# A change to a kernel

A Trainium2 kernel in raw Bass. Each change is traced through the code before it is run; then its result is given, and at the end why.

## The inputs

From the reference program:

~~~python
D_MODEL = 1024
BATCH = 1
SEQ = 256
DEPTH = 1
D_RNN = 1024
N_RNN_BLOCKS = 16
RNN_BLOCK = D_RNN // N_RNN_BLOCKS
CONV_WIDTH = 4
LRU_C = 8.0
N_HEADS = 16
N_KV_HEADS = 4
HEAD_DIM = 64
ROT_DIM = HEAD_DIM // 4
ROPE_THETA = 500000.0
N_IDX_HEADS = 8
IDX_DIM = 64
IDX_ROT_DIM = IDX_DIM // 4
TOPK_MAX = 256
Q_BLOCK = 128
D_FF = -(-8 * D_MODEL // (3 * 256)) * 256
EPS = 1e-6
IN_SPLITS = (D_RNN, D_RNN, N_HEADS * HEAD_DIM, N_KV_HEADS * HEAD_DIM, N_KV_HEADS * HEAD_DIM,
             N_IDX_HEADS * IDX_DIM, IDX_DIM, N_IDX_HEADS, D_MODEL, D_MODEL)
D_IN = sum(IN_SPLITS)
DEPTH_2 = 2
BLOCK_Q = 128
ROPE_THETA_2 = 10000.0
GRID_W = 64
D_FF_2 = 2816
N_EVEN = (DEPTH_2 + 1) // 2
N_ODD = DEPTH_2 // 2
GMLP_GROUPS = 8
GMLP_GROUP_DIM = 64
GMLP_CHUNK = 128
GMLP_WIDTH = GMLP_GROUPS * GMLP_GROUP_DIM
DIFF_HEADS = 4
DIFF_D = 64
DIFF_V = 2 * DIFF_D
MLA_HEADS = 8
MLA_Q_RANK = 256
MLA_KV_RANK = 128
MLA_NOPE = 64
MLA_ROPE = 32
MLA_V = 64
GQA_Q_HEADS = 8
GQA_KV_HEADS = 2
def setup_inputs(seed=0):
    out = dict(first_inputs(seed))
    for name, value in second_inputs(seed + 1).items():
        if name != "x":
            out[name + "_2"] = value
    return out
def setup_inputs(seed=0):
    import zlib
    import numpy as np
    out = dict(_drawn_inputs(seed))
    spreads = {}
    factors = {'rg_b_a': 8.0,
     'rg_b_x': 8.0,
     'ffn1_norm_2': 8.0,
     'ffn2_norm_2': 8.0,
     'ev_norm_2': 4.751,
     'ev_sgu_norm_2': 8.0,
     'ev_b_s_2': 8.0,
     'ev_q_norm_2': 8.0,
     'ev_k_norm_2': 8.0,
     'ev_lam_q1_2': 64.0,
     'ev_lam_k1_2': 64.0,
     'ev_lam_q2_2': 8.0,
     'ev_lam_k2_2': 6.014,
     'ev_sub_norm_2': 62.666,
     'od_norm_2': 8.0,
     'od_cq_norm_2': 29.805,
     'od_ckv_norm_2': 31.465,
     'od_mla_q_norm_2': 25.799,
     'od_mla_k_norm_2': 24.071,
     'od_gqa_q_norm_2': 31.326,
     'od_gqa_k_norm_2': 23.097}
    for name, (base, spread) in spreads.items():
        noise = np.random.default_rng([zlib.crc32(name.encode()), seed]).standard_normal(out[name].shape)
        drawn = base * np.exp(spread * noise) if base else spread * noise
        out[name] = __import__('jax').numpy.asarray(drawn.astype(out[name].dtype))
    for name, factor in factors.items():
        out[name] = (out[name] * factor).astype(out[name].dtype)
    return out
~~~

## The kernel

This version passes the check below. Parts that the changes do not touch are left out, as marked.

~~~python
from contextlib import ExitStack
from dataclasses import dataclass, field
import numpy as np
import concourse.bass as bass
from concourse import mybir
F32 = mybir.dt.float32
F32R = mybir.dt.float32r
BF16 = mybir.dt.bfloat16
I32 = mybir.dt.int32
ALU = mybir.AluOpType
ACT = mybir.ActivationFunctionType
AXX = mybir.AxisListType.X
S = 256
# ... lines 14 to 17 left out
NHL = 6
CHUNK = 1024
MASKED = -3.0e38
TAKEN = -3.3e38
BIG = 1.0e30
COLS = {}
ROWS = {}
ROPE = {"idx": (0, 8), "full": (16, 32), "mla": (80, 16), "axial": (112, 32)}
# ... lines 26 to 32 stand in the diff
        at += n
    COLS["n"] = at
    at = 0
    for name, n in (("ln_g", 64), ("ln_b", 64), ("sgu", 512),
                    ("dq", 64), ("dk", 64), ("lam", 256), ("sub", 128), ("mq", 96), ("mk", 96),
                    ("gq", 64), ("gk", 64)):
        ROWS[name] = (at, n)
        at += n
# ... lines 41 to 55 left out
    def up(self, name, key=None, by=1):
        self.count[name] += by
        if key is not None:
            self.value[(name, key)] = self.count[name]
        return self.sems[name], by
    def on(self, name, key):
        return self.sems[name], self.value[(name, key)] if self.counted else 1
# ... lines 63 to 71 left out
class Product:
    w: str
    c0: int
    n: int
    k_lo: int
    k_hi: int
    src: tuple
    banks: tuple
    features: bool = False
    wide: bool = False
# ... lines 82 to 87 stand in the diff
    spans: dict = field(default_factory=dict)
    passes: list = field(default_factory=list)
    free: dict = field(default_factory=dict)
    need: dict = field(default_factory=dict)
    def end(self, b):
        return [p for p in self.passes if p[1] == b][-1]
def build(nc, a, out):
    with ExitStack() as ctx:
        def sb(name, shape, dt=F32, c=ctx):
            return c.enter_context(nc.sbuf_tensor(name, shape, dt))
        RW = sb("RW", [128, ROWS["n"]])
# ... lines 99 to 104 stand in the diff
        RAW = [sb(f"RAW{i}", [128, CHUNK]) for i in range(NRAW)]
# ... lines 106 to 112 stand in the diff
            PGF = sb("PGF", [128, D], F32, c1)
            RSF = sb("RSF", [128, S], F32, c1)
        with ExitStack() as c1:
            AR = sb("AR", [128, 8, S], F32, c1)
            AG = sb("AG", [128, 8, S], F32, c1)
        with ExitStack() as c1:
            AT1 = sb("AT1h", [128, 8, S], F32R, c1), sb("AT1l", [128, 8, S], F32R, c1)
            QKI = sb("QKI", [128, 2, 1856], F32, c1)
# ... lines 121 to 124 left out
            T = sb("T", [128, 2, 2, 2, S], F32, c1)
# ... lines 126 to 133 left out
        with ExitStack() as c1:
# ... lines 135 to 139 left out
            WS = sb("WS", [128, 8, 128], F32, c1)
# ... lines 141 to 165 left out
        PX = ctx.enter_context(nc.psum_tensor("PX", [128, 8, 512], F32))
        PB = [PX[:, i, :] for i in range(8)]
        names = ["d_x0", "d_x1", "d_id", "d_co", "d_rp", "d_rw", "d_bd", "d_ws", "d_pg", "d_pf", "d_out", "hi",
                 "lo", "mm", "dve", "jk", "zero", "masked", "xsqv", "xn", "xt", "x_hi", "x_lo", "rs", "hT",
                 "f_right", "f_gate", "f_rs", "f_silu", "f_up", "f_mult", "f_hi", "f_lo", "xadd", "n_T", "n_hi", "n_lo", "b_m", "b_x", "b_T",
                 "b_hi", "b_lo", "lam", "lam_a", "evac", "ik", "ikT", "iqT", "iq", "isc", "relu", "iacc",
# ... lines 172 to 177 left out
        up, on, last = sg.up, sg.on, sg.last
        def col(name, t=0):
            i = COLS[name] + t
            return CO[:, i:i + 1]
# ... lines 182 to 189 left out
        stream = []
        A, B = (0, 1), (2, 3)
        LEAD, WO_BLOCKS, NG = 2, 0, 11
        def product(w, c0, n, src, banks, ks=(0, 8), blocks=0, lead=0, **more):
            p = Product(w, c0, n, ks[0], ks[1], src, banks, first=len(stream), blocks=blocks, lead=lead, **more)
            kt = min(8, CHUNK // n)
            for k in range(p.k_lo, p.k_hi, kt):
                p.spans[len(stream)] = (k, min(k + kt, p.k_hi))
                stream.append((w, k, min(kt, p.k_hi - k), c0, n))
            chunks = list(p.spans)
            nb = n // 128 if p.features and not p.wide else 2
            cut = len(chunks) - blocks
            p.passes = [(i, b) for b in range(nb) for i in chunks[:lead]]
# ... lines 203 to 210 stand in the diff
        XR0 = product("w_in", 0, 512, AT0, B, features=True)
        XR1 = product("w_in", 512, 512, AT0, A, features=True)
        GR0 = product("w_in", 1024, 512, AT0, B, features=True)
        GR1 = product("w_in", 1536, 512, AT0, A, features=True)
        GA0 = product("w_in", 4168, 512, AT0, B)
        GA1 = product("w_in", 4680, 512, AT0, A)
        GB0 = product("w_in", 5192, 512, AT0, B)
        GB1 = product("w_in", 5704, 512, AT0, A)
        RO = [product("w_rnn_out", c * 512, 512, AT1, (B, A)[c]) for c in range(2)]
        AO = [product("w_att_out", c * 512, 512, AT0, (B, A)[c]) for c in range(2)]
        WO = [product("w_o", c * 512, 512, AT1, (B, A)[c], blocks=(WO_BLOCKS, 4)[c]) for c in range(2)]
        def feed_forward(wgu, wd, banks, by_blocks, blocks_out):
            P, Q = banks
            groups = [product(wgu, 0, 512, AT0, P, blocks=4 if by_blocks else 0),
                      product(wgu, 512, 512, AT0, Q, lead=LEAD if by_blocks else 0)]
            for g in range(2, NG):
                groups.append(product(wgu, 512 * g, 512, AT0, (0, 1, 2, 3) if g % 2 else (4, 5, 6, 7), features=True,
                                      wide=True))
            down = [product(wd, 512 * c, 512, FT, (Q, P)[c], (0, 22), blocks=blocks_out if c else 0) for c in range(2)]
            return groups, down
        F = {0: feed_forward("ffn0_w_gu", "w_ffn_down", (B, A), True, 4),
             1: feed_forward("ffn1_w_gu_2", "ffn1_w_down_2", (A, B), True, 0)}
# ... lines 233 to 235 left out
        E = {n: product("ev_w_in_2", *COLUMNS[n], AT0, (B, A)[x % 2]) for x, n in enumerate(EVEN_ORDER)}
        EO = [product("ev_w_out_2", c * 512, 512, AT0, (A, B)[c], (0, 4), closes=False) for c in range(2)]
        EP = [product("ev_w_out_2", c * 512, 512, AT0, (A, B)[c], (4, 8), opens=False, blocks=2) for c in range(2)]
        F[2] = feed_forward("ffn2_w_gu_2", "ffn2_w_down_2", (B, A), True, 0)
        F[3] = feed_forward("ffn1_w_gu_2b", "ffn1_w_down_2b", (A, B), False, 0)
        O = {n: product("od_w_in_2", *COLUMNS[n], AT0, (B, A)[x % 2]) for x, n in enumerate(ODD_ORDER)}
        CKV = AT3[0][:, 2:3, :], AT3[1][:, 2:3, :]
        UKV = [product("od_w_ukv_2", c * 512, 512, CKV, (A, B)[c], (0, 1)) for c in range(2)]
        UQ = [product("od_w_uq_2", c0, n, AT3, (A, B)[c0 // 512], (0, 2)) for c0, n in ((0, 512), (512, 256))]
        OO = [product("od_w_out_2", c * 512, 512, AT0, (A, B)[c], (4, 8), closes=False, shift=4, blocks=2)
              for c in range(2)]
        OP = [product("od_w_out_2", c * 512, 512, AT0, (A, B)[c], (0, 4), opens=False, shift=4, blocks=2)
              for c in range(2)]
        F[4] = feed_forward("ffn2_w_gu_2b", "ffn2_w_down_2b", (B, A), True, 0)
        def load(e, i):
            w, k0, kt, c0, n = stream[i]
            if i >= NRAW:
                e.wait_ge(*on("lo", i - NRAW))
            src = a[w][k0 * 128:(k0 + kt) * 128, c0:c0 + n].rearrange("(t p) n -> p t n", p=128)
            dst = RAW[i % NRAW][:, 0:kt * n].rearrange("p (t n) -> p t n", t=kt)
            e.dma_start(dst, src).then_inc(*up(f"d_w{i % NRAW}", i, 16))
        final_pass = {}
        for _p in [IQ, IKW, KV, Q0, Q1, XR0, XR1, GR0, GR1, GA0, GA1, GB0, GB1, *RO, *AO, *WO, *E.values(),
                   *EO, *EP, *O.values(), *UKV, *UQ, *OO, *OP, *(x for f in F.values() for y in f for x in y)]:
            for _i, _b in _p.passes:
                final_pass[_i] = (_i, _b)
        def hi(e, i):
            if i < len(stream):
                m = stream[i][2] * stream[i][4]
                e.wait_ge(*on(f"d_w{i % NRAW}", i))
                if i >= NHL:
                    e.wait_ge(*on("mm", final_pass[i - NHL]))
                e.activation(WH[i % NHL][:, 0:m], RAW[i % NRAW][:, 0:m], ACT.Copy).then_inc(*up("hi", i))
        def lo(e, i):
            if i < len(stream):
                m = stream[i][2] * stream[i][4]
                e.wait_ge(*on("hi", i))
                e.tensor_tensor(WL[i % NHL][:, 0:m], RAW[i % NRAW][:, 0:m], WH[i % NHL][:, 0:m].bitcast(F32),
                                ALU.subtract).then_inc(*up("lo", i))
        def mm_wide(e, p, i, low):
            k0, k1 = p.spans[i]
            w = (WL if low else WH)[i % NHL]
            e.wait_ge(*(on("lo", i) if low else on("hi", i)))
            for t, bank in enumerate(p.banks):
                if i == p.first and not low:
                    for s, key in p.free.get(bank, ()):
                        e.wait_ge(*on(s, key))
                for k in range(k0, k1):
                    f = slice((k - k0) * p.n + t * 128, (k - k0) * p.n + t * 128 + 128)
                    if low:
                        ins = e.matmul(PB[bank][:, 0:S], w[:, f], p.src[0][:, k, :], start=False, stop=k == p.k_hi - 1,
                                       skip_group_check=True)
                    else:
                        ins = e.matmul(PB[bank].rearrange("p (h s) -> p h s", h=2), w[:, f], AT0B[:, :, k, :],
                                       start=k == p.k_lo, stop=False, skip_group_check=True)
            ins.then_inc(*up("mm", (i, low)))
        def mm(e, p, i, b):
            k0, k1 = p.spans[i]
# ... lines 294 to 301 left out
            ends = i == p.passes[-1][0] and p.closes
            def times(x, w, k, **kw):
                j = (k - k0) * p.n
                if p.features:
                    return e.matmul(o, w[:, j:j + p.n][:, f], p.src[x][:, k ^ p.shift, :], skip_group_check=True, **kw)
                return e.matmul(o, p.src[x][:, k ^ p.shift, f], w[:, j:j + p.n], **kw)
            e.wait_ge(*on("hi", i))
            if i == p.first and p.opens:
                for s, key in p.free.get(bank, ()):
                    e.wait_ge(*on(s, key))
            for k in range(k0, k1):
# ... lines 313 to 325 stand in the diff
                    ins = times(1, h, k, start=False, stop=ends and k == k1 - 1)
            ins.then_inc(*up("mm", (i, b)))
        def root(e, v, y, t, n, factor, name, key):
            c = (factor * 3 / 256) ** (1 / 15)
            bits = float(0x5F3759DF - 2 ** 31 - 130000 + round(float(np.log2(c)) * 2 ** 23))
            e.tensor_scalar(t.bitcast(I32), v.bitcast(I32), 1, None, ALU.logical_shift_right).then_inc(*up("dve"))
            e.wait_ge(*last("dve"))
# ... lines 333 to 348 left out
        def rstd(e, v, y, t, n, width, name, key, factor=1.0):
# ... lines 350 to 352 left out
        def cond_square(e, dst, src, total, key, scale=1.0):
            e.activation(dst, src, ACT.Square, scale=scale, accum_out=total).then_inc(*up("jk", key))
        def turned(e, bank, parts, name, key):
            for j, s in enumerate(parts):
                ins = e.transpose(PB[bank][0:s.shape[1], j * 128:j * 128 + 128], s, ID[:, :])
            ins.then_inc(*up(name, key))
# ... lines 359 to 361 left out
        def pe_in_turn(e, q):
            if q == 0:
                e.wait_ge(*on("d_id", "id"))
            e.wait_ge(*on(f"d_x{q}", "x"))
            turned(e, 4 + q, [X[:, b, t * 128:t * 128 + 128] for t in (2 * q, 2 * q + 1) for b in range(2)], "xt", q)
        wake = small(1)
        def act_wake(e):
            e.wait_ge(*on("zero", "ones"))
            e.activation(wake, ONES[:, 0:1], ACT.Exp).then_inc(*up("warm", "first"))
        def pe_wake(e, n):
            e.wait_ge(*on("zero", "ones"))
            for i in range(n):
# ... lines 374 to 391 stand in the diff
            e.wait_ge(*on(f"d_x{2 * c}", "x"))
            if c:
                e.wait_ge(*on("jk", ("in", 0)))
            cond_square(e, JK[:, 0, :], X[:, 0, c * 512:c * 512 + 512], ss_in[:, 2 * c:2 * c + 1], ("in", c))
        def dve_in_square(e, c):
            e.wait_ge(*on(f"d_x{2 * c + 1}", "x"))
            e.wait_ge(*on(f"d_x{2 * c}", "x"))
            if c:
                e.wait_ge(*on("xsqv", 0))
            x = X[:, 1, c * 512:c * 512 + 512]
            e.scalar_tensor_tensor(JK[:, 1, :], x, 1.0, x, ALU.mult, ALU.mult,
                                   accum_out=ss_in[:, 2 * c + 1:2 * c + 2]).then_inc(*up("xsqv", c))
# ... lines 404 to 411 left out
        def act_in_diag(e):
            e.wait_ge(*on("rs", "in"))
            e.wait_ge(*on("d_id", "id"))
            for b in range(2):
                e.activation(DIAG[:, b * 128:b * 128 + 128], ID[:, :], ACT.Copy,
                             scale=rs_in[:, b:b + 1]).then_inc(*up("rsT", ("d", b)))
# ... lines 418 to 426 left out
        IQ.need = {(k, b): [("x_lo", k)] for k in range(8) for b in range(2)}
        def attention(name, units, d, dv, qt, pt, slots, bank_q, maps=2, first=0, **more):
            n = len(units)
            at = dict(name=name, units=units, d=d, dv=dv, qt=qt, pt=pt, slots=slots, maps=maps, first=first,
# ... lines 431 to 451 left out
        def act_q(e, at, g):
# ... lines 453 to 458 left out
            e.activation(at["qt"][0:r, g % ring, :], PB[6][0:r, :], ACT.Copy,
                         scale=at.get("q_scale", 1.0)).then_inc(*up("att_q", (at["name"], g)))
        def pe_scores(e, at, u):
# ... lines 462 to 475 left out
            if d == 64:
                ins = e.matmul(pv, q[:, u % 4 * 128:u % 4 * 128 + 128], at["kt"](h)[:, :, 0:nk], start=True, stop=True)
            else:
                for i in range(2):
                    j = (u % 2 * 2 + i) * 128
                    ins = e.matmul(pv[:, i, :], q[0:d, j:j + 128], at["kt"](h + i)[0:d, 0:nk], start=True, stop=True)
            ins.then_inc(*up("att_s", (at["name"], u)))
        def slot(at, u):
            i = (u + at["first"]) % len(at["slots"])
            return at["slots"][i]
        def free_slot(e, at, u):
# ... lines 487 to 489 left out
            else:
                for s, key in at.get("slot_free", {}).get(u, ()):
                    e.wait_ge(*on(s, key))
        def dve_max(e, at, u):
# ... lines 494 to 497 left out
            if "bias" in at:
# ... lines 499 to 501 left out
                for i in range(2):
                    ins = e.tensor_tensor_reduce(out=sl[:, i, :], in0=pv[:, i, :], in1=at["bias"](b, nk), scale=1.0,
                                                 scalar=3.0e38, op0=ALU.add, op1=ALU.min, accum_out=nm[:, i:i + 1])
                ins.then_inc(*up("att_m", (at["name"], u)))
# ... lines 506 to 511 left out
        def act_exp(e, at, u):
# ... lines 513 to 518 left out
            for i in range(2):
                j = 2 * u + i
                if "bias" in at:
                    ins = e.activation(sl[:, i, :], sl[:, i, :], ACT.Exp, bias=at["nm"][:, j:j + 1], scale=-1.0,
                                       accum_out=at["ls"][:, j:j + 1])
                else:
                    ins = e.activation(sl[:, i, :], pv[:, i, :], ACT.Exp, bias=at["nm"][:, j:j + 1],
                                       scale=at["qs"](b, h)[:, i:i + 1], accum_out=at["ls"][:, j:j + 1])
            ins.then_inc(*up("att_e", (at["name"], u)))
        def dve_diff(e, at, u):
# ... lines 529 to 533 left out
            e.tensor_scalar(rl[:, 1:2], rl[:, 1:2], at["lam"], None, ALU.mult).then_inc(*up("dve"))
# ... lines 535 to 552 left out
        def act_p(e, at, u):
# ... lines 554 to 559 left out
            else:
                for s, key in at.get("pt_free", {}).get(u, ()):
                    e.wait_ge(*on(s, key))
            e.activation(at["pt"][:, (u + at["first"]) % ring, 0:m], PB[6][:, 0:m],
                         ACT.Copy).then_inc(*up("att_p", (at["name"], u)))
        def pe_values(e, at, u):
            b, h, nk = at["units"][u]
            nb, dv = nk // 128, at["dv"]
            pt = at["pt"][:, (u + at["first"]) % at["pt"].shape[1], :]
# ... lines 569 to 574 left out
            for i in range(at["maps"]):
                o = PB[7][:, (u % 4 * at["maps"] + i) * dv:(u % 4 * at["maps"] + i) * dv + dv]
                for k in range(nb):
                    j = (i * nb + k) * 128
                    ins = e.matmul(o, pt[:, j:j + 128], at["v"](k, h + i), start=k == 0, stop=k == nb - 1)
            ins.then_inc(*up("att_v", (at["name"], u)))
# ... lines 581 to 596 left out
        def pool_begin(e):
# ... lines 598 to 601 left out
            for w, name in enumerate(("rg_w_a", "rg_w_x")):
# ... lines 603 to 608 left out
        def act_iq(e, b):
            e.wait_ge(*on("mm", IQ.end(b)))
            if b == 0:
                e.wait_ge(*on("rs", "in"))
            e.activation(QKI[:, b, 1280:1600], PB[IQ.banks[b]][:, 0:320], ACT.Copy, scale=rs_in[:, b:b + 1]).then_inc(*up("evac", ("iq", b)))
        def act_ikw(e, b):
            e.wait_ge(*on("mm", IKW.end(b)))
            e.activation(QKI[:, b, 1600:1856], PB[IKW.banks[b]][:, 0:256], ACT.Copy,
                         scale=rs_in[:, b:b + 1]).then_inc(*up("evac", ("ik", b)))
        def dve_iw(e, b):
            e.wait_ge(*on("evac", ("ik", b)))
            e.wait_ge(*on("rs", "in"))
            e.tensor_scalar(iw[:, 8 * b:8 * b + 8], PB[IKW.banks[b]][:, 256:264], rs_in[:, b:b + 1],
                            (8 ** -0.5) * (64 ** -0.5), ALU.mult, ALU.mult).then_inc(*up("ik", b))
        def act_kv(e, b):
            e.wait_ge(*on("mm", KV.end(b)))
            e.activation(QKI[:, b, 1024:1280], PB[KV.banks[b]][:, 0:256], ACT.Copy,
                         scale=rs_in[:, b:b + 1]).then_inc(*up("evac", ("k", b)))
            e.activation(V1[:, b, :], PB[KV.banks[b]][:, 256:512], ACT.Copy,
# ... lines 628 to 662 left out
        KV.free = {A[b]: [("evac", ("iq", b))] for b in range(2)}
        Q0.free = {B[b]: [("ik", b)] for b in range(2)}
        Q1.free = {A[b]: [("evac", ("v", b))] for b in range(2)}
        XR0.free = {B[b]: [("evac", ("q0", b))] for b in range(2)}
        XR1.free = {A[b]: [("evac", ("q1", b))] for b in range(2)}
        GR0.free = {B[0]: [("rnn_t", (0, 0))], B[1]: [("rnn_t", (0, 1))]}
        GR1.free = {A[0]: [("rnn_t", (1, 0))], A[1]: [("rnn_t", (1, 1))]}
        GA0.free = {B[0]: [("rnn_t", (2, 0))], B[1]: [("rnn_t", (2, 1))]}
        GA1.free = {A[0]: [("rnn_t", (3, 0))], A[1]: [("rnn_t", (3, 1))]}
        GB0.free = {B[b]: [("evac", ("ga0", b))] for b in range(2)}
        GB1.free = {A[b]: [("evac", ("ga1", b))] for b in range(2)}
        for c in range(2):
# ... lines 675 to 677 left out
            RO[c].need = {(k, b): [("rnn_lo", k // 2)] for k in range(8) for b in range(2)}
            AO[c].need = {(k, b): [("o_lo", ("a", k // 4, b))] for k in range(8) for b in range(2)}
            WO[c].need = {(k, b): [("m_lo", (k // 4, b))] for k in range(8) for b in range(2)}
        sp, u_, w_, z_, l_ = small(8), small(8), small(8), small(8), small(8)
        sph, spn, hba, hbx = small(8), small(8), small(8), small(8)
        lam8 = CO[:, COLS["lam"]:COLS["lam"] + 8]
        def dve_lam(e, i):
            step = lambda: up("dve")
            if i == 0:
                e.wait_ge(*on("d_co", "co"))
                e.tensor_scalar(w_, lam8, -1.0, None, ALU.mult).then_inc(*step())
                e.wait_ge(*last("dve"))
                e.tensor_scalar(sp, w_, 0.0, None, ALU.max).then_inc(*step())
                e.tensor_tensor(u_, w_, lam8, ALU.min).then_inc(*up("lam", 0))
            elif i == 1:
                e.wait_ge(*on("lam_a", 0))
                e.tensor_scalar(w_, u_, 1.0, None, ALU.add).then_inc(*up("lam", 1))
            else:
                e.wait_ge(*on("lam_a", 1))
                e.tensor_scalar(w_, w_, -1.0, None, ALU.add).then_inc(*step())
                e.wait_ge(*last("dve"))
                e.tensor_scalar(z_, w_, 0.0, None, ALU.is_equal).then_inc(*step())
                e.wait_ge(*last("dve"))
                e.tensor_tensor(w_, w_, z_, ALU.add).then_inc(*step())
                e.wait_ge(*last("dve"))
                e.reciprocal(w_, w_).then_inc(*step())
                e.wait_ge(*last("dve"))
                e.tensor_tensor(w_, w_, u_, ALU.mult).then_inc(*step())
                e.wait_ge(*last("dve"))
                e.tensor_tensor(w_, w_, l_, ALU.mult).then_inc(*step())
                e.tensor_tensor(z_, z_, u_, ALU.mult).then_inc(*step())
                e.wait_ge(*last("dve"))
                e.tensor_tensor(w_, w_, z_, ALU.add).then_inc(*step())
                e.wait_ge(*last("dve"))
                e.tensor_tensor(sp, sp, w_, ALU.add).then_inc(*step())
                e.wait_ge(*last("dve"))
                e.tensor_scalar(sph, sp, 2.0, None, ALU.mult).then_inc(*step())
                e.tensor_scalar(spn, sp, -4.0, None, ALU.mult).then_inc(*step())
                e.tensor_scalar(hba, CO[:, COLS["b_a"]:COLS["b_a"] + 8], 0.5, None, ALU.mult).then_inc(*step())
                e.tensor_scalar(hbx, CO[:, COLS["b_x"]:COLS["b_x"] + 8], 0.5, None, ALU.mult).then_inc(*up("lam", 2))
        def act_lam(e, i):
            e.wait_ge(*on("lam", i))
# ... lines 720 to 725 left out
        def act_conv(e, p, x):
# ... lines 727 to 730 left out
            e.activation(XC[:, p % 2, x, :], XR[:, t, 0:S], ACT.Identity, bias=col("conv_b", t),
                         scale=col("conv_w", t)).then_inc(*up("rnn_c", (p, x)))
        def dve_conv(e, p, x):
            t, xc = 2 * p + x, XC[:, p % 2, x, :]
            e.wait_ge(*on("rnn_c", (p, x)))
            for j in range(1, 4):
                e.scalar_tensor_tensor(xc, XR[:, t, j:j + S], col("conv_w", 8 * j + t), xc, ALU.mult,
# ... lines 738 to 740 left out
        def pe_gates(e, p):
            xc = XC[:, p % 2, :, :]
            banks = (B, A)[p % 2]
# ... lines 744 to 746 left out
            for w in range(2):
                e.wait_ge(*on(*gate_free[p][w]))
                for x in range(2):
                    ins = e.matmul(PB[banks[w]][:, x * S:x * S + S], bd[:, w, 2 * p + x, :], xc[:, x, :],
                                   start=True, stop=True)
                ins.then_inc(*up("rnn_g", (p, w)))
        def rnn_tiles(p):
            a0, n = (T[:, p % 2, j, :, :] for j in range(2))
            return a0, n, AR[:, 2 * p:2 * p + 2, :], AG[:, 2 * p:2 * p + 2, :]
        def act_gates(e, p):
            a0, n, r, g = rnn_tiles(p)
            banks = (B, A)[p % 2]
            e.wait_ge(*on("rnn_g", (p, 0)))
            if p == 0:
                e.wait_ge(*on("lam", 2))
            if p >= 2:
                e.wait_ge(*on("rnn_u", p - 2))
            for x in range(2):
                t = 2 * p + x
                ins = e.activation(n[:, x, :], PB[banks[0]][:, x * S:x * S + S], ACT.Tanh, bias=hba[:, t:t + 1], scale=0.5)
            ins.then_inc(*up("rnn_t", (p, 0)))
            e.wait_ge(*on("rnn_g", (p, 1)))
            for x in range(2):
                t = 2 * p + x
                ins = e.activation(g[:, x, :], PB[banks[1]][:, x * S:x * S + S], ACT.Tanh, bias=hbx[:, t:t + 1], scale=0.5)
            ins.then_inc(*up("rnn_t", (p, 1)))
# ... lines 773 to 776 left out
        def act_decay(e, p):
            a0, n, r, g = rnn_tiles(p)
            e.wait_ge(*on("rnn_t", (p, 0)))
            for x in range(2):
                t = 2 * p + x
                ins = e.activation(r[:, x, :], n[:, x, :], ACT.Tanh, bias=sph[:, t:t + 1], scale=sph[:, t:t + 1])
            ins.then_inc(*up("rnn_e", (p, 0)))
            for x in range(2):
                t = 2 * p + x
                ins = e.activation(a0[:, x, :], n[:, x, :], ACT.Exp, bias=spn[:, t:t + 1], scale=spn[:, t:t + 1])
            ins.then_inc(*up("rnn_e", (p, 1)))
# ... lines 788 to 887 left out
        def act_ik(e):
            e.wait_ge(*on("ikT", "ik"))
            e.wait_ge(*on("zero", "ikt"))
            e.activation(IKT[0:64, 0, 0, :], PB[7][0:64, S:2 * S], ACT.Copy).then_inc(*up("iq", "k0"))
# ... lines 892 to 1062 left out
        def gain(n, t):
            return col(GAIN[n][0], GAIN[n][1] + t)
# ... lines 1065 to 1087 left out
        def dve_post(e, n, b, c):
# ... lines 1089 to 1091 left out
            if c == 0:
                e.scalar_tensor_tensor(x, m, y, x, ALU.mult, ALU.add).then_inc(*up("b_x", (n, b, 0)))
# ... lines 1094 to 1097 left out
            e.tensor_tensor(x, m, x, ALU.add).then_inc(*up("b_x", (n, b, 1)))
        def act_squares(e, n, b, c):
            if n in POST:
                e.wait_ge(*on("b_x", (n, b, c)))
# ... lines 1102 to 1115 left out
        def pe_turn_block(e, n, b, c):
            e.wait_ge(*(on("b_x", (n, b, c)) if n in POST else on("xadd", (n, 1, b))))
            for s, key in BLOCK_FREE[n].get((b, c), ()):
                e.wait_ge(*on(s, key))
            turned(e, 4 + 2 * b + c, [X[:, b, t * 128:t * 128 + 128] for t in range(4 * c, 4 * c + 4)], "b_T", (n, b, c))
        def act_block_hi(e, n, b, c):
            bank = PB[4 + 2 * b + c]
            e.wait_ge(*on("b_T", (n, b, c)))
            for i in range(4):
                t = 4 * c + i
                ins = e.activation(AT0[0][:, t, b * 128:b * 128 + 128], bank[:, i * 128:i * 128 + 128], ACT.Copy,
                                   scale=gain(n, t))
            ins.then_inc(*up("b_hi", (n, b, c)))
        def dve_block_lo(e, n, b, c):
            bank = PB[4 + 2 * b + c]
            e.wait_ge(*on("b_hi", (n, b, c)))
            for i in range(4):
                t = 4 * c + i
                ins = e.scalar_tensor_tensor(AT0[1][:, t, b * 128:b * 128 + 128], bank[:, i * 128:i * 128 + 128],
                                             gain(n, t), AT0[0][:, t, b * 128:b * 128 + 128].bitcast(F32), ALU.mult,
                                             ALU.subtract)
            ins.then_inc(*up("b_lo", (n, b, c)))
        def pe_turn_x(e, n, q):
            c = q // 2
            e.wait_ge(*on("xadd", (n, c, 1)))
            for s, key in TURN_FREE[n].get(q, ()):
# ... lines 1142 to 1156 left out
        def turned_by(n, p):
            if n in BY_BLOCKS:
                p.need = {(k, b): [("b_lo", (n, b, k // 4))] for k in range(8) for b in range(2)}
            else:
                p.need = {(k, b): [("n_lo", (n, k))] for k in range(8) for b in range(2)}
# ... lines 1162 to 1237 left out
        for f in range(5):
# ... lines 1239 to 1243 left out
            for c in range(2):
                down[c].free = {x: [("f_gate" if x < 2 else "f_up", (f, 9))] for x in down[c].banks}
                down[c].need = {(k, b): [("f_lo", (f, k // 2))] for k in range(22) for b in range(2)}
        def after_products(f, first, second):
            for p, keys in ((F[f][0][0], first), (F[f][0][1], second)):
# ... lines 1249 to 1265 left out
        def dve_even_tables(e, i):
# ... lines 1267 to 1275 left out
            elif i == 8:
                g = row("lam").rearrange("p (a c d) -> p a c d", a=2, c=2)
                e.tensor_tensor(g[:, :, 0], g[:, :, 0], g[:, :, 1], ALU.mult).then_inc(*up("dve"))
                e.wait_ge(*last("dve"))
                e.tensor_reduce(s_lam, g[:, :, 0], AXX, ALU.add).then_inc(*up("lam", "e"))
            else:
# ... lines 1282 to 1285 left out
                e.tensor_scalar(col("sub"), col("sub"), 1.0 - LAM0, None, ALU.mult).then_inc(*up("tab", "e"))
        def act_even_lam(e):
            e.wait_ge(*on("lam", "e"))
# ... lines 1289 to 1374 left out
        AT_B = attention(
# ... lines 1376 to 1379 left out
            v=lambda k, h: V2[:, k, (h // 2) * 128:(h // 2) * 128 + 128], lam=lamc,
# ... lines 1381 to 1398 left out
        def out_part(w, j):
            tile, c0, t0 = {"b": (OUT2, 512, 4), "c": (OUT3, 512, 0), "d": (OUT3, 0, 4)}[w]
            return tile[:, j, c0:c0 + 512], t0
# ... lines 1402 to 1406 left out
        def act_out_hi(e, w, j):
            o, t0 = out_part(w, j)
            e.wait_ge(*on("oT", (w, j)))
            e.activation(AT0[0][:, t0:t0 + 4, j * 128:j * 128 + 128], PB[7][:, :].rearrange("p (h s) -> p h s", h=4),
                         ACT.Copy, scale=col("sub") if w == "b" else 1.0).then_inc(*up("o_hi", (w, j)))
        def dve_out_lo(e, w, j):
# ... lines 1413 to 1417 left out
            if w == "b":
                e.scalar_tensor_tensor(lo_, pv, col("sub"), hi_, ALU.mult, ALU.subtract).then_inc(*up("o_lo", (w, j)))
            else:
                e.tensor_tensor(lo_, pv, hi_, ALU.subtract).then_inc(*up("o_lo", (w, j)))
        def pe_mix(e, q):
# ... lines 1423 to 1425 left out
            for g in range(4 * q, 4 * q + 4):
                j = (g - 4 * q) * 128
                ins = e.matmul(PB[A[q]][:, j:j + 128].rearrange("p (c d) -> p c d", c=2), WS[:, g, :],
                               GV[:, :, g * 64:g * 64 + 64], start=True, stop=True)
            ins.then_inc(*up("gmix", q))
        def dve_mix(e, q):
            e.wait_ge(*on("gmix", q))
            e.wait_ge(*on("evac", ("u", 1)))
            for g in range(4 * q, 4 * q + 4):
                j = (g - 4 * q) * 128
                ins = e.scalar_tensor_tensor(OUT2[:, :, g * 64:g * 64 + 64],
                                             PB[A[q]][:, j:j + 128].rearrange("p (c d) -> p c d", c=2), col("b_s", g),
                                             GU[:, :, g * 64:g * 64 + 64], ALU.add, ALU.mult)
            ins.then_inc(*up("gout", q))
        def pe_turn_g(e, q):
# ... lines 1441 to 1443 left out
            turned(e, B[q], [OUT2[:, b, t * 128:t * 128 + 128] for t in (2 * q, 2 * q + 1) for b in range(2)], "mT", ("e", q))
        def act_g_hi(e, q):
            e.wait_ge(*on("mT", ("e", q)))
            e.activation(AT0[0][:, 2 * q:2 * q + 2, :].rearrange("p t s -> p (t s)"), PB[B[q]][:, :],
                         ACT.Copy).then_inc(*up("m_hi", ("e", q)))
        def dve_g_lo(e, q):
            e.wait_ge(*on("m_hi", ("e", q)))
            e.tensor_tensor(AT0[1][:, 2 * q:2 * q + 2, :].rearrange("p t s -> p (t s)"), PB[B[q]][:, :],
# ... lines 1452 to 1462 left out
        EO[1].free = {B[b]: [("m_lo", ("e", b))] for b in range(2)}
        for c in range(2):
            EO[c].need = {(k, b): [("m_lo", ("e", k // 2))] for k in range(4) for b in range(2)}
            EP[c].need = {(k, b): [("o_lo", ("b", b))] for k in range(4, 8) for b in range(2)}
# ... lines 1467 to 1470 left out
        def dve_odd_tables(e, i):
            if i == 16:
                e.tensor_tensor(gkq, col("mq"), col("mk"), ALU.mult).then_inc(*up("tab", "o"))
# ... lines 1474 to 1604 left out
        AT_D = attention(
            "d", [(b, h, 256) for b in range(2) for h in range(0, 8, 2)], 96, 64, QTC, PT3, rooms, 6, first=8,
# ... lines 1607 to 1619 left out
        def act_cq_hi(e, q):
            e.wait_ge(*on("cqT", q))
            for i, t in enumerate(((2,), (0, 1))[q]):
                e.activation(AT3[0][:, t, :], PB[(A[0], 7)[q]][:, i * S:i * S + S], ACT.Copy,
                             scale=col("cq", t)).then_inc(*up("cq_hi", t))
        def dve_cq_lo(e, q):
            e.wait_ge(*on("cq_hi", (2, 1)[q]))
            for i, t in enumerate(((2,), (0, 1))[q]):
                e.scalar_tensor_tensor(AT3[1][:, t, :], PB[(A[0], 7)[q]][:, i * S:i * S + S], col("cq", t),
# ... lines 1629 to 1670 left out
        def pe_keys4(e, q):
            e.wait_ge(*on("heads", "k"))
            bank = (*A, *B)[q]
            e.wait_ge(*on("evac", (("uq0", 0), ("uq0", 1), ("uq1", 0), ("uq1", 1))[q]))
            turned(e, bank, [kh[:, b, 2 * q + i] for i in range(2) for b in range(2)], "mk", q)
        def act_keys4(e, q):
            bank = (*A, *B)[q]
# ... lines 1678 to 1685 left out
        UKV[1].free = {B[b]: [("evac", (O_OUT[ODD_ORDER[2]], b))] for b in range(2)}
        UQ[0].free = {A[b]: [("uv", (0, b))] for b in range(2)}
        UQ[1].free = {B[b]: [("uv", (1, b))] for b in range(2)}
        OO[0].free = {A[b]: [("mkT", b)] for b in range(2)}
        OO[1].free = {B[b]: [("mkT", 2 + b)] for b in range(2)}
        for c in range(2):
            UKV[c].need = {(0, b): [("cq_lo", 2)] for b in range(2)}
            UQ[c].need = {(k, b): [("cq_lo", k)] for k in range(2) for b in range(2)}
            OO[c].need = {(k, b): [("o_lo", ("c", b))] for k in range(4) for b in range(2)}
            OP[c].need = {(k, b): [("o_lo", ("d", b))] for k in range(4, 8) for b in range(2)}
# ... lines 1696 to 1713 left out
        def dense(e, p, x0, x1=None):
            for i, b in p.passes[x0:x0 + 1 if x1 is None else x1]:
                mm(e, p, i, b)
        def pe_group(e, f, g):
            p = F[f][0][g]
            for x, (i, b) in enumerate(p.passes):
# ... lines 1720 to 1727 left out
        def pe_begin(e, n, p):
            for x, (i, b) in enumerate(p.passes):
# ... lines 1730 to 1733 left out
        def pe_down(e, f, c):
            p = F[f][1][c]
            for x, (i, b) in enumerate(p.passes):
# ... lines 1737 to 1776 left out
        def act_group(e, f, g):
            for x, i in enumerate(F[f][0][g].spans):
# ... lines 1779 to 1782 left out
        def act_down(e, f, c):
            for x, i in enumerate(F[f][1][c].spans):
# ... lines 1785 to 1792 left out
        def act_begin(e, n, p):
            for x, i in enumerate(p.spans):
# ... lines 1795 to 1801 left out
        def dve_tables(e, f, g):
            if f == 0:
                for i in EVEN_TABLES.get(g, ()):
# ... lines 1805 to 1808 left out
        def dve_group(e, f, g):
            for x, i in enumerate(F[f][0][g].spans):
# ... lines 1811 to 1814 left out
        def dve_downs(e, f, c):
            for x, i in enumerate(F[f][1][c].spans):
# ... lines 1817 to 1828 left out
        def dve_begin(e, n, p):
            for x, i in enumerate(p.spans):
# ... lines 1831 to 1836 left out
            xin = a["x"].rearrange("o (b p) d -> p (o b) d", p=128)
            e.dma_start(X[:, :, c * 256:c * 256 + 256], xin[:, :, c * 256:c * 256 + 256]).then_inc(*up(f"d_x{c}", "x", 16))
        def sp_tables(e):
            e.dma_start(RP[:, :, 0:16], a["rope"][:, :, 0:16]).then_inc(*up("d_rp", "rp", 16))
            e.dma_start(RW[:, 0:128], a["rows"][0:128].partition_broadcast(128)).then_inc(*up("d_rw", "rw", 16))
        def sp_tables_later(e):
            e.dma_start(RP[:, :, 16:NROPE], a["rope"][:, :, 16:NROPE]).then_inc(*up("d_rp", "later", 16))
# ... lines 1844 to 1863 stand in the diff
            dense(e, Q0, 1, 3)
            pe_index(e, 0, 0)
            pe_index(e, 0, 1)
            dense(e, Q0, 3, 4)
            pe_index(e, 0, 2)
            pe_index(e, 0, 3)
            pe_iq(e, 1)
# ... lines 1871 to 2184 left out
            dense(e, F[4][0][0], 0, 1)
            pe_turn_block(e, 'f4', 1, 0)
            pe_turn_block(e, 'f4', 1, 1)
            dense(e, F[4][0][0], 1, 4)
            dense(e, F[4][0][1], 0, 2)
            dense(e, F[4][0][0], 4, 8)
            dense(e, F[4][0][1], 2, 4)
        def act_first_mixer(e):
# ... lines 2193 to 2214 stand in the diff
            act_ikw(e, 1)
            hi(e, 10)
            hi(e, 11)
            hi(e, 12)
            hi(e, 13)
            hi(e, 14)
            act_kv(e, 0)
            act_kv(e, 1)
# ... lines 2223 to 2508 left out
        def act_odd_mixer(e):
# ... lines 2510 to 2603 left out
            act_squares(e, 'f4', 1, 0)
            hi(e, 391)
            hi(e, 392)
            act_squares(e, 'f4', 1, 1)
            act_block_hi(e, 'f4', 1, 0)
            hi(e, 393)
            act_block_hi(e, 'f4', 1, 1)
            hi(e, 394)
# ... lines 2612 to 2633 stand in the diff
            lo(e, 9)
            dve_ln(e, 0)
            lo(e, 10)
            lo(e, 11)
            dve_ln(e, 1)
            lo(e, 12)
            rope(e, 0)
            lo(e, 13)
# ... lines 2642 to 2647 left out
            dve_lam(e, 1)
# ... lines 2649 to 2672 left out
            dve_lam(e, 2)
# ... lines 2674 to 3038 left out
            pool_causal(e, 0)
            pool_causal(e, 1)
            pool_chosen(e, 0)
            pool_chosen(e, 1)
        def sync_program(e):
            sp_x(e, 0)
            load(e, 0)
# ... lines 3046 to 3056 stand in the diff
                load(e, i)
            for c in range(2):
                for b in range(2):
                    e.wait_ge(*on("xadd", ("out", c, b)))
                    e.dma_start(out[b * 128:b * 128 + 128, c * 512:c * 512 + 512],
                                X[:, b, c * 512:c * 512 + 512]).then_inc(*up("d_out", (c, b), 16))
            e.wait_ge(*on("d_out", (1, 1)))
# ... lines 3064 to 3143 left out
def rope_table():
    def angles(pos, theta, half):
        inv = np.float32(theta) ** (-np.arange(half, dtype=np.float32) / np.float32(half))
        return pos.astype(np.float32)[:, None] * inv.astype(np.float32)[None, :]
    pos = np.arange(S)
    parts = []
    axial = np.concatenate([angles(pos // 64, 10000.0, 16), angles(pos % 64, 10000.0, 16)], axis=1)
    for ang in (angles(pos, 500000.0, 8), angles(pos, 10000.0, 32), angles(pos, 10000.0, 16), axial):
        parts += [np.cos(ang.astype(np.float64)), np.sin(ang.astype(np.float64))]
    t = np.concatenate(parts, axis=1).astype(np.float32)
    return np.ascontiguousarray(t.reshape(2, 128, NROPE).transpose(1, 0, 2))
def kernel(**inputs):
    import numpy as _np
    import concourse.bacc as _bacc
    from concourse import mybir as _mybir
    from concourse.bass_utils import run_bass_kernel_spmd as _run
    g = {k: _np.asarray(v) for k, v in inputs.items()}
# ... lines 3161 to 3170 stand in the diff
                for n in ("od_mla_q_norm_2", "od_mla_k_norm_2")], axis=0).T,
        "rows": _np.concatenate([g[n].reshape(-1) for n in (
            "idx_k_ln_g", "idx_k_ln_b", "ev_sgu_norm_2", "ev_q_norm_2",
            "ev_k_norm_2", "ev_lam_q1_2", "ev_lam_k1_2", "ev_lam_q2_2", "ev_lam_k2_2", "ev_sub_norm_2",
            "od_mla_q_norm_2", "od_mla_k_norm_2")] + [
                g[n].reshape(2, 2, 16).transpose(1, 0, 2).reshape(-1)
                for n in ("od_gqa_q_norm_2", "od_gqa_k_norm_2")]),
        "mix_post": g["norm_mix_post"][0], "ffn_post": g["norm_ffn_post"][0],
        "ws": g["ev_w_s_2"][0].transpose(2, 0, 1),
    }
    for n in ("w_in", "w_rnn_out", "w_att_out", "w_o", "w_ffn_down", "ev_w_in_2",
              "ev_w_out_2", "od_w_in_2", "od_w_uq_2", "od_w_ukv_2", "od_w_out_2"):
        arrays[n] = g[n][0]
    halves = _np.arange(64).reshape(2, 2, 16).transpose(1, 0, 2).reshape(-1)
    within = _np.arange(arrays["od_w_in_2"].shape[1])
    within[416:1056] = 416 + (64 * _np.arange(10)[:, None] + halves[None, :]).reshape(-1)
    within[928:1184] = within[928:1184].reshape(4, 64)[[3, 0, 1, 2]].reshape(-1)
    arrays["od_w_in_2"] = arrays["od_w_in_2"][:, within]
    def in_turn(gate, upper):
        return _np.concatenate([w[:, i:i + 256] for i in range(0, DFF, 256) for w in (gate, upper)], axis=1)
# ... lines 3191 to 3198 left out
    for n, v in arrays.items():
        v = _np.ascontiguousarray(v)
        feeds[f"in_{n}_dram"] = v
        aps[n] = nc.dram_tensor(f"in_{n}_dram", v.shape, _mybir.dt.from_np(v.dtype), kind="ExternalInput").ap()
    out = nc.dram_tensor("out_0_dram", (1, S, D), _mybir.dt.float32, kind="ExternalOutput").ap()
# ... lines 3204 to 3206 left out
~~~

## The check

Each version is built for the chip and then run in the instruction-level simulator with its race detector on. The run must end, and the outputs must be finite and agree with the reference within bounds. A version can fail by a data race, a semaphore race, a deadlock, NaN or inf, wrong values, a read of memory that it has not written, or a refusal by the build. The simulator fills memory that was never written with NaN and refuses most reads of bytes that still belong to an earlier tile. The race detector takes semaphore waits and drains, with what follows from them, as order. Queue order serves between TensorE's matmuls and transposes, except in the row-tile case below; on another engine it does not order a compute instruction's write after an earlier compute instruction's read, whatever the distance. It also counts as data races, when nothing orders them, two engines on one PSUM bank and 32-partition quadrant, reads included; two matmuls from different row tiles of one tiling mode into one bank and quadrant; and two Pool instructions in which different Q7 cores both read or both write the same 16 partitions, the cores being counted from each operand's start partition. A wait on an engine's compute instruction covers its earlier compute instructions. Most reads of SBUF or PSUM bytes last written under another tensor's name are refused, padding included.

## Change 1, to the kernel above

~~~diff
--- before.py
+++ after.py
@@ -26,7 +26,7 @@
 NROPE = 176
 def _tables():
     at = 0
-    for name, n in (("conv_w", 32), ("conv_b", 8), ("b_a", 8), ("b_x", 8), ("lam", 8), ("mix_pre", 8),
+    for name, n in (("conv_w", 32), ("conv_b", 8), ("b_a", 8), ("b_x", 8), ("lam", 8),
                     ("ffn_pre", 8), ("ffn1", 16), ("ffn2", 16), ("ev", 8), ("od", 8), ("b_s", 8),
                     ("cq", 2), ("ckv", 1), ("sub", 1), ("mq", 1), ("mk", 1)):
         COLS[name] = at
@@ -82,6 +82,7 @@
     blocks: int = 0
     lead: int = 0
     shift: int = 0
+    inputs_first: bool = False
     opens: bool = True
     closes: bool = True
     first: int = 0
@@ -99,6 +100,8 @@
         RP = sb("RP", [128, 2, NROPE])
         CO = sb("CO", [128, COLS["n"]])
         SM = sb("SM", [128, 938])
+        IDB = sb("IDB", [128, 136])
+        ID, MIX_PRE = IDB[:, 0:128], IDB[:, 128:136]
         X = sb("X", [128, 2, D])
         AT0B = sb("AT0", [128, 2, 8, S], F32R)
         AT0 = AT0B[:, 0], AT0B[:, 1]
@@ -106,7 +109,6 @@
         WH = [sb(f"WH{i}", [128, CHUNK], F32R) for i in range(NHL)]
         WL = [sb(f"WL{i}", [128, CHUNK], F32R) for i in range(NHL)]
         SR = sb("SR", [128, 4, 512])
-        ID = sb("ID", [128, 128])
         JK = sb("JK", [128, 2, 512], BF16)
         with ExitStack() as c1:
             FT = sb("FTh", [128, 22, S], F32R, c1), sb("FTl", [128, 22, S], F32R, c1)
@@ -203,8 +205,17 @@
             p.passes += [(i, b) for i in chunks[lead:cut] for b in range(nb)]
             p.passes += [(i, b) for b in range(nb) for i in chunks[cut:]]
             return p
-        IQ = product("w_in", 3584, 320, AT0, A)
-        IKW = product("w_in", 3904, 264, AT0, B)
+        def side_by_side(ps, cuts):
+            for p in ps:
+                p.first = len(stream) + ps.index(p)
+            for k0, k1 in cuts:
+                for p in ps:
+                    p.spans[len(stream)] = (k0, k1)
+                    p.passes += [(len(stream), b) for b in range(2)]
+                    stream.append((p.w, k0, k1 - k0, p.c0, p.n))
+        IQ = Product("w_in", 3584, 320, 0, 8, AT0, A, inputs_first=True)
+        IKW = Product("w_in", 3904, 264, 0, 8, AT0, B)
+        side_by_side([IQ, IKW], ((0, 2), (2, 5), (5, 8)))
         KV = product("w_in", 3072, 512, AT0, A)
         Q0 = product("w_in", 2048, 512, AT0, B)
         Q1 = product("w_in", 2560, 512, AT0, A)
@@ -313,13 +324,16 @@
                 for s, key in p.need.get((k ^ p.shift, b), ()):
                     e.wait_ge(*on(s.replace("_lo", "_hi"), key))
                 times(0, h, k, start=k == p.k_lo and begins, stop=False)
-            if not p.need:
+            inputs_last = p.need and not p.inputs_first
+            if not inputs_last:
                 for k in range(k0, k1):
+                    for s, key in p.need.get((k ^ p.shift, b), ()):
+                        e.wait_ge(*on(s, key))
                     times(1, h, k, start=False, stop=False)
             e.wait_ge(*on("lo", i))
             for k in range(k0, k1):
-                ins = times(0, l, k, start=False, stop=ends and not p.need and k == k1 - 1)
-            if p.need:
+                ins = times(0, l, k, start=False, stop=ends and not inputs_last and k == k1 - 1)
+            if inputs_last:
                 for k in range(k0, k1):
                     for s, key in p.need.get((k ^ p.shift, b), ()):
                         e.wait_ge(*on(s, key))
@@ -374,18 +388,16 @@
                 ins = e.matmul(PB[3][:, 0:128], ONES, ONES, start=True, stop=True)
             ins.then_inc(*up("awake", n))
         def act_in_hi(e, q):
-            if q == 0:
-                e.wait_ge(*on("d_co", "co"))
             e.wait_ge(*on("xt", q))
             for i in range(2):
                 t = 2 * q + i
                 e.activation(AT0[0][:, t, :], PB[4 + q][:, i * S:i * S + S], ACT.Copy,
-                             scale=col("mix_pre", t)).then_inc(*up("x_hi", t))
+                             scale=MIX_PRE[:, t:t + 1]).then_inc(*up("x_hi", t))
         def dve_in_lo(e, q):
             e.wait_ge(*on("x_hi", 2 * q + 1))
             for i in range(2):
                 t = 2 * q + i
-                e.scalar_tensor_tensor(AT0[1][:, t, :], PB[4 + q][:, i * S:i * S + S], col("mix_pre", t),
+                e.scalar_tensor_tensor(AT0[1][:, t, :], PB[4 + q][:, i * S:i * S + S], MIX_PRE[:, t:t + 1],
                                        AT0[0][:, t, :].bitcast(F32), ALU.mult, ALU.subtract).then_inc(*up("x_lo", t))
         def act_in_square(e, c):
             e.wait_ge(*on(f"d_x{2 * c + 1}", "x"))
@@ -1844,20 +1856,25 @@
             e.dma_start(RW[:, 128:ROWS["n"]],
                         a["rows"][128:ROWS["n"]].partition_broadcast(128)).then_inc(*up("d_rw", "later", 16))
         def act_tables(e):
-            e.dma_start(ID[:, :], a["ident"]).then_inc(*up("d_id", "id", 16))
+            e.dma_start(IDB[:, :], a["ident"]).then_inc(*up("d_id", "id", 16))
             e.dma_start(CO[:, :], a["cols"]).then_inc(*up("d_co", "co", 16))
         def pe_first_mixer(e):
             pe_in_turn(e, 0)
             pe_wake(e, 4)
             pe_in_turn(e, 1)
+            dense(e, IQ, 0, 1)
             pe_in_turn(e, 2)
-            dense(e, IQ, 0, 1)
+            dense(e, IQ, 1, 2)
+            dense(e, IKW, 0, 1)
             pe_in_turn(e, 3)
-            dense(e, IQ, 1, 6)
-            dense(e, IKW, 0, 4)
+            dense(e, IKW, 1, 2)
+            dense(e, IQ, 2, 4)
+            dense(e, IKW, 2, 4)
+            dense(e, IQ, 4, 6)
+            dense(e, IKW, 4, 6)
+            dense(e, KV, 0, 2)
             pe_in_spread(e)
-            dense(e, IKW, 4, 6)
-            dense(e, KV, 0, 8)
+            dense(e, KV, 2, 8)
             dense(e, Q0, 0, 1)
             pe_ik(e)
             pe_iq(e, 0)
@@ -2193,22 +2210,22 @@
             act_in_hi(e, 0)
             hi(e, 0)
             act_in_hi(e, 1)
+            hi(e, 1)
             act_in_hi(e, 2)
-            hi(e, 1)
             hi(e, 2)
             act_in_hi(e, 3)
             hi(e, 3)
-            hi(e, 4)
             act_in_square(e, 0)
             act_in_square(e, 1)
+            hi(e, 4)
             hi(e, 5)
             hi(e, 6)
             hi(e, 7)
+            act_iq(e, 0)
+            act_iq(e, 1)
+            act_in_diag(e)
             hi(e, 8)
             hi(e, 9)
-            act_in_diag(e)
-            act_iq(e, 0)
-            act_iq(e, 1)
             act_in_spread(e)
             act_lam(e, 0)
             act_ikw(e, 0)
@@ -2612,22 +2629,22 @@
             hi(e, 395)
             hi(e, 396)
         def dve_first_mixer(e):
-            dve_lam(e, 0)
             dve_in_lo(e, 0)
             lo(e, 0)
             dve_in_lo(e, 1)
+            lo(e, 1)
             dve_in_lo(e, 2)
-            lo(e, 1)
             lo(e, 2)
             dve_in_lo(e, 3)
             lo(e, 3)
+            dve_in_square(e, 0)
+            dve_in_square(e, 1)
             lo(e, 4)
-            dve_in_square(e, 0)
             lo(e, 5)
-            dve_in_square(e, 1)
             dve_in_norm(e)
             lo(e, 6)
             lo(e, 7)
+            dve_lam(e, 0)
             lo(e, 8)
             dve_iw(e, 0)
             dve_iw(e, 1)
@@ -3046,11 +3063,12 @@
             sp_x(e, 1)
             sp_x(e, 2)
             load(e, 1)
+            load(e, 2)
             sp_x(e, 3)
-            load(e, 2)
-            load(e, 3)
+            for i in range(3, 6):
+                load(e, i)
             sp_tables(e)
-            for i in range(4, 11):
+            for i in range(6, 11):
                 load(e, i)
             sp_tables_later(e)
             for i in range(11, len(stream)):
@@ -3161,10 +3179,10 @@
     def cols(name):
         return g[name].reshape(-1, 128)
     arrays = {
-        "x": g["x"], "rg_w_a": g["rg_w_a"], "rg_w_x": g["rg_w_x"], "ident": _np.eye(128, dtype=_np.float32),
+        "x": g["x"], "rg_w_a": g["rg_w_a"], "rg_w_x": g["rg_w_x"], "ident": _np.concatenate([_np.eye(128, dtype=_np.float32), cols("norm_mix_pre").T], axis=1),
         "rope": rope_table(),
         "cols": _np.concatenate([cols(n) for n in (
-            "conv_w", "conv_b", "rg_b_a", "rg_b_x", "rg_lambda", "norm_mix_pre", "norm_ffn_pre",
+            "conv_w", "conv_b", "rg_b_a", "rg_b_x", "rg_lambda", "norm_ffn_pre",
             "ffn1_norm_2", "ffn2_norm_2", "ev_norm_2", "od_norm_2", "ev_b_s_2", "od_cq_norm_2",
             "od_ckv_norm_2", "ev_sub_norm_2")] + [
                 _np.concatenate([g[n].reshape(-1)[:64], _np.ones(64, _np.float32)]).reshape(1, 128)
~~~

### Trace

1. The hunks, in order.
   - `_tables`: drops "mix_pre" (8 columns), so CO narrows and later columns shift.
   - Product: gains `inputs_first`.
   - SBUF: IDB [128,136] replaces ID [128,128]; ID and MIX_PRE are slices of it.
   - `side_by_side`: builds IQ (banks 0,1) and IKW (banks 2,3) over stream 0..5 in alternation.
   - `mm`: input-low products may precede the weight-low ones.
   - `act_in_hi`, `dve_in_lo`: scale comes from MIX_PRE; ACT's `d_co` wait is gone.
   - `act_tables`: DMA of 136 columns on `d_id`.
   - PE, ACT, DVE and SP orders are rearranged.
   - Host: "ident" gains norm_mix_pre, "cols" loses it.

2. Columns. Both `_tables` and the host list drop the entry between lambda and ffn_pre. The preceding sizes are 32+8+8+8+8 = 64, so ffn_pre starts at 64 on both sides. `cols("norm_mix_pre")` is (8,128); its transpose is (128,8), and beside the eye it gives (128,136), matching IDB. Column t holds elements t*128..t*128+127, as `MIX_PRE[:, t:t + 1]` expects. A remaining user of `col("mix_pre", ...)` would have to sit in unseen lines; the GAIN table is left out.

3. Space. IDB adds 32 bytes per partition and CO loses 32. ID already stood outside the scoped blocks, so the base of those blocks is unchanged. A 136-column fp32 row is 544 bytes, and both slices start on 4-byte boundaries, which is legal for TensorE, a ScalarE pointer scale and a VectorE pointer scalar.

4. Can `ps.index(p)` go wrong on a dataclass? For IQ identity matches at 0. For IKW, equality with IQ compares w ("w_in" both), then c0, 3584 against 3904, and stops there, before any access pattern is compared. The index is 1. `len(stream)` is 0 in that loop, so the firsts are 0 and 1.

5. Running `side_by_side`:
   - cut (0,2): IQ gets 0, IKW gets 1
   - cut (2,5): IQ gets 2, IKW gets 3
   - cut (5,8): IQ gets 4, IKW gets 5

   Each k in 0..7 occurs once per product. The widest chunk is 3*320 = 960, within CHUNK 1024. The tuple `(p.w, k0, k1 - k0, p.c0, p.n)` fits `w, k0, kt, c0, n` in `load`. Old chunking was also three plus three, so KV still starts at 6 and every literal index from 6 on, such as `hi(e, 10)`, keeps its meaning. IQ.passes is (0,0),(0,1),(2,0),(2,1),(4,0),(4,1); IKW's is the same with 1,3,5.

6. Accumulation flags. `start=k == p.k_lo and begins` fires at chunk 0 for IQ and at chunk 1 for IKW; the definition of `begins` is left out. `ends` is chunk 4 or 5. For IQ `need` is filled and `inputs_first` true, so `inputs_last` is False: input-low products, then weight-low with stop at k=7. For empty need, `inputs_last` is `{}`, and `not {}` is True, the old behaviour. For other filled products it is True, again as before. The open groups lie in banks 0,1,2,3 and the transposes in 4..7, so no `first_mm` clears another group's bits. `pe_wake` wrote bank 3 earlier on PE and closed its group.

7. IKW has no `need`; who orders its reads of AT0? Before IKW (1,0), PE ran IQ (0,0), whose loops wait x_hi 0,1 and x_lo 0,1. Before IKW (3,0) come `dense(e, IQ, 2, 4)`, waiting for k 2..4. Before IKW (5,0) come IQ's k 5..7. The keys cover all of S, so both b are covered. KV's first pass follows all eight.

8. MIX_PRE. `act_in_hi` waits only for `xt`. PE waited `on("d_id", "id")` in `pe_in_turn(e, 0)` before the transposes that raise xt, so the DMA comes before ACT's read by way of PE. `dve_in_lo` waits for x_hi from ACT, which extends the chain to DVE.

9. Who else leaned on ACT's dropped `d_co` wait? ACT reads CO in `act_conv`, which needs gates on later parts; `act_lam(e, 0)` waits `on("lam", 0)`, raised after DVE's own `d_co` wait. On DVE, `dve_lam(e, 0)` moved behind `lo(e, 7)`; ahead of it are in_lo, lo, square and norm, and the printed part of those reads no CO. So DVE's wait precedes its first visible use.

10. Could the new start deadlock?
   - PE's IQ (0,0) needs hi 0, x_lo 1 and lo 0. ACT gives x_hi 0,1 after xt 0, then hi 0; DVE gives x_lo 0,1, then lo 0. None needs turn 2.
   - PE then turns 2. ACT by then can do `act_in_hi(e, 1)` (turn 1 precedes IQ) and `hi(e, 1)`, and DVE in_lo 1 and lo 1.
   - IKW (1,0) before turn 3 needs hi 1 and lo 1, both ahead of `act_in_hi(e, 3)`.
   - IQ (2,b) needs x_hi 4 from act_in_hi 2, and lo 2, which follows in_lo 2.

11. The middle. `hi(e, 6)` waits for mm (0,1), `hi(e, 7)` for mm (1,1); `final_pass` is built from passes, so slots 0 and 1 of WH have the right last readers. `act_iq` needs IQ's (4,b) and rs "in". `dve_in_norm` stands after lo 5, whose hi 5 waits for no matmul. KV (6,0) waits for evac iq 0 and 1, through `KV.free`; ACT reaches those after hi 7, and hi 7 needs PE only up to IKW (1,1). This closes without a cycle.

12. `pe_in_spread` now follows KV's (6,0),(6,1). Its bank is in omitted lines. The old order ran it while bank 0/1 held IQ not yet evacuated and 2/3 held open IKW sums, which points to a bank among 4..7, so KV's banks 0 and 1 are apart. ACT's diag now follows act_iq, with its own rs and d_id waits; PE has no later work that ACT needs before it. hi 8 waits for (2,1), hi 9 for (3,1), both already issued.

13. Later: hi 12 waits for (6,1), hi 14 for (8,1), which needs hi 8 and lo 8; lo 8 follows `dve_lam(e, 0)`, waiting only for the CO DMA. `dve_iw` waits for act_ikw, which needs IKW (5,b). All lie ahead.

14. SP. `load(e, 2)` now precedes `sp_x(e, 3)`. Should the ring be short, it would wait for at most an early lo, obtainable from x parts 0 and 1. Loads 3..5, then 6..10, leave none out and none twice. Each slot's increments stay in index order.

15. The squares keep `jk` and `xsqv` chains; JK halves differ by engine. evac order on ACT stays iq 0, iq 1, then ik, so the counts agree with their keys.

16. Weighing: nothing printed fails. The riskiest new access is ACT reading MIX_PRE without a DMA wait of its own, closed by `e.wait_ge(*on("d_id", "id"))` on PE before xt; next is IKW's unguarded AT0 reads, closed by IQ's preceding passes. The remaining risk sits in omitted lines (spread, GAIN). The forecast is that the version will pass.

Verdict before the run: it passes the check (chance of passing: 90 in 100).

### Result

The version passed the check.

## Why change 1 passed

A near version failed with a data race:

~~~text
PsumBankConflict: PSUM bank conflict (core 0): DVE READ(PX) and the earlier Activation READ(PX) both use PSUM bank 4, partitions 0-31, and nothing orders them: the earlier instruction is Activation instruction #5 and engine DVE is only synchronized with Activation instructions through #4.
Prior Instruction I-11911 : ACT Activation out=[dt.float32r@AT0_set+256:[[4096, 128], [1, 256]]] in=[dt.float32@PX_set+2304:[[4096, 128], [1, 256]], 0, dt.float32@IDB_set+129:[[136, 128], [1, 1]], 0] func=ActivationFunctionType.Copy  update:S[s_x_hi]++1
[cut]
~~~

From that version to this one:

~~~diff
--- before.py
+++ after.py
@@ -395,7 +395,7 @@
                              scale=MIX_PRE[:, t:t + 1]).then_inc(*up("x_hi", t))
         def dve_in_lo(e, q):
+            e.wait_ge(*on("x_hi", 2 * q + 1))
             for i in range(2):
                 t = 2 * q + i
-                e.wait_ge(*on("x_hi", t))
                 e.scalar_tensor_tensor(AT0[1][:, t, :], PB[4 + q][:, i * S:i * S + S], MIX_PRE[:, t:t + 1],
                                        AT0[0][:, t, :].bitcast(F32), ALU.mult, ALU.subtract).then_inc(*up("x_lo", t))
~~~

The easiest place to break is the shared read of PSUM banks 4 to 7. For each `q`, `act_in_hi` issues two ACT reads of bank `4 + q`, at columns `i * S`, and `dve_in_lo` reads the same columns of the same bank. This version waits once, before its loop, with `e.wait_ge(*on("x_hi", 2 * q + 1))`. That is the count of the second activation, so both ACT reads are complete before DVE's first.

The near version waited on `on("x_hi", t)` inside the loop. For `q` = 0 and `t` = 0 it waits only for the first activation, while the second may still be reading bank 4.

The message names that second one. I-11911 reads `PX_set+2304`, which is 4*512 + 256 (bank 4, second half), with scale `IDB_set+129`, column 1 of `MIX_PRE`. It is Activation instruction #5, and DVE is synchronized only through #4. The columns are disjoint, but the bank and quadrant are the same.

The rule is in the message and in the Trainium skill's PSUM page. By that page, two engines on one bank and 32-partition quadrant collide, ACT and DVE reads included, and the chip raises an error and mostly returns wrong data.

The wait in `dve_in_lo` is older than change 1; the risks that the change itself adds close as well. `MIX_PRE` arrives under `d_id`, which PE waits for before the transposes that raise `xt`. IKW's reads of `AT0` follow IQ's waits on the same k ranges.

The trace in hindsight. The forecast was right. Steps 7, 8 and 10 carried it: input order through IQ's passes, `MIX_PRE` through `d_id` and `xt`, and no cycle at the start. One detail in step 11 is false: `KV.free` is keyed by bank, so KV (6,0) waits only for evac iq 0, and (6,1) waits for iq 1. The absence of a cycle stands.

The trace never tested ACT and DVE reading one bank. Step 8 used x_hi only to carry the DMA order, and step 6 looked only at matmul groups, so the near version's risk went unexamined.

Step 12 inferred the spread's bank from left-out lines, step 6 leaned on the unseen `begins`, and step 14 on the unseen `NRAW`. The pass settles for the simulator the doubts about the spread, about other users of the removed column and about ACT's dropped `d_co` wait. It settles nothing about the chip.

To carry over. When two engines read one PSUM bank and quadrant in several instructions each, check that each access is ordered after all of the other engine's earlier accesses to that bank and quadrant, not only after the one that touched the same columns.
